# A change to a kernel

A Trainium2 kernel in Tile. Each change is traced through the code before it is run; then its result is given, and at the end why.

## The inputs

From the reference program:

~~~python
D_MODEL = 1024
BATCH = 1
SEQ = 512
DEPTH = 1
DEC_BATCH = 1
DEC_SEQ = 64
PAST_LEN = 128
CHUNK = 64
Q_BLOCK = 128
EPS = 1e-6
NEG = -1e30
D_MLSTM = D_MODEL
H_M = 4
DH_M = D_MLSTM // H_M
CONV_W = 4
H_A = 8
NOPE = 128
ROPE = 64
V_DIM = 128
Q_LORA = 384
KV_LORA = 256
D_ATT = H_A * V_DIM
ROPE_THETA = 10000.0
ATT_SCALE = (NOPE + ROPE) ** -0.5
SPLITS = (D_MLSTM, D_MLSTM, H_M, H_M, D_MLSTM, D_MLSTM, Q_LORA, KV_LORA, ROPE, D_ATT, D_MODEL, D_MODEL)
N_IN = D_MLSTM * 4 + H_M * 2 + Q_LORA + KV_LORA + ROPE + D_ATT + D_MODEL * 2
kernel_name = "mlstm_mla_gated_hybrid_stream_step"
_drawn_inputs = setup_inputs
def setup_inputs(seed: int = 0) -> dict:
    key = jax.random.key(seed)
    ks = jax.random.split(key, 32)
    f32 = jnp.float32
    def nrm(k, shape, scale):
        return jax.random.normal(k, shape, f32) * scale
    def gain(k, shape):
        return 1.0 + 0.02 * jax.random.normal(k, shape, f32)
    b_i = nrm(ks[0], (DEPTH, H_M), 0.1)
    b_f = jnp.linspace(3.0, 6.0, H_M, dtype=f32)[None, :] + nrm(ks[1], (DEPTH, H_M), 0.1)
    return {
        "x_prompt": nrm(ks[2], (BATCH, SEQ, D_MODEL), 1.0),
        "x_sample": nrm(ks[3], (DEC_BATCH, DEC_SEQ, D_MODEL), 1.0),
        "cache_ckv": nrm(ks[4], (DEPTH, DEC_BATCH, PAST_LEN, KV_LORA), 1.0),
        "cache_kr": nrm(ks[5], (DEPTH, DEC_BATCH, PAST_LEN, ROPE), 1.0),
        "state_conv": nrm(ks[6], (DEPTH, DEC_BATCH, CONV_W - 1, D_MLSTM), 1.0),
        "state_C": nrm(ks[7], (DEPTH, DEC_BATCH, H_M, DH_M, DH_M), 0.5),
        "state_n": nrm(ks[8], (DEPTH, DEC_BATCH, H_M, DH_M), 0.5),
        "state_m": nrm(ks[9], (DEPTH, DEC_BATCH, H_M), 1.0),
        "norm_g": gain(ks[10], (DEPTH, D_MODEL)),
        "w_in": nrm(ks[11], (DEPTH, D_MODEL, N_IN), D_MODEL ** -0.5),
        "b_if": jnp.concatenate([b_i, b_f], axis=-1),
        "conv_w": nrm(ks[12], (DEPTH, CONV_W, D_MLSTM), CONV_W ** -0.5),
        "conv_b": nrm(ks[13], (DEPTH, D_MLSTM), 0.02),
        "wq_m": nrm(ks[14], (DEPTH, H_M, DH_M, DH_M), DH_M ** -0.5),
        "wk_m": nrm(ks[15], (DEPTH, H_M, DH_M, DH_M), DH_M ** -0.5),
        "hnorm_g": gain(ks[16], (DEPTH, H_M, DH_M)),
        "qn_g": gain(ks[17], (DEPTH, Q_LORA)),
        "w_uq": nrm(ks[18], (DEPTH, Q_LORA, H_A * (NOPE + ROPE)), Q_LORA ** -0.5),
        "kvn_g": gain(ks[19], (DEPTH, KV_LORA)),
        "w_ukv": nrm(ks[20], (DEPTH, KV_LORA, H_A * (NOPE + V_DIM)), KV_LORA ** -0.5),
        "g_qn": gain(ks[21], (DEPTH, NOPE)),
        "g_qr": gain(ks[22], (DEPTH, ROPE)),
        "g_kn": gain(ks[23], (DEPTH, NOPE)),
        "g_kr": gain(ks[24], (DEPTH, ROPE)),
        "w_pm": nrm(ks[25], (DEPTH, D_MLSTM, D_MODEL), D_MLSTM ** -0.5),
        "w_pa": nrm(ks[26], (DEPTH, D_ATT, D_MODEL), D_ATT ** -0.5),
        "w_out": nrm(ks[27], (DEPTH, D_MODEL, D_MODEL), D_MODEL ** -0.5),
    }
def setup_inputs(seed=0):
    import zlib
    import numpy as np
    out = dict(_drawn_inputs(seed))
    spreads = {}
    factors = {'cache_kr': 3.616,
     'hnorm_g': 8.0,
     'qn_g': 8.0,
     'kvn_g': 2.88,
     'g_qn': 8.0,
     'g_qr': 8.0,
     'g_kn': 8.0}
    for name, (base, spread) in spreads.items():
        noise = np.random.default_rng([zlib.crc32(name.encode()), seed]).standard_normal(out[name].shape)
        drawn = base * np.exp(spread * noise) if base else spread * noise
        out[name] = __import__('jax').numpy.asarray(drawn.astype(out[name].dtype))
    for name, factor in factors.items():
        out[name] = (out[name] * factor).astype(out[name].dtype)
    return out
~~~

## The kernel

This version passes the check below. Parts that the changes do not touch are left out, as marked.

~~~python
from contextlib import ExitStack
import concourse.bass as bass
from concourse import mybir
from concourse._compat import with_exitstack
F32 = mybir.dt.float32
F32R = mybir.dt.float32r
BF16 = mybir.dt.bfloat16
AF = mybir.ActivationFunctionType
ALU = mybir.AluOpType
AX = mybir.AxisListType
P = 128
D = 1024
SEQ, DEC, PAST = 512, 64, 128
T = SEQ + DEC
TK = SEQ + PAST + DEC
TP = SEQ + P
H_M, DH = 4, 256
H_A, NOPE, ROPE, VD = 8, 128, 64, 128
QL, KL = 384, 256
QH = NOPE + ROPE
KB = D // P
EPS = 1e-6
NEG = -1e30
SCALE = float(QH) ** -0.5
HT = T // 2
START = "X0 A Q X1 C0 X2 B C1 S X3 X4 T0 L T1 T3 C3 C2 C4 T2 R T4 J"
PLAN = "G0 K0 Z0 H0 Z1 K1 H1 G2 G1 Z2 P0 H2 Z3 Z4 H3 G3 K2 P1 H4 G4 Z5 Z6 H5 G5 K3 Z7 P2 H6 H7 G6 G7 P3"
O_X, O_V, O_I, O_O, O_Z = 0, 1024, 2048, 2056, 3080
O_CQ, O_KV, O_ZA, O_GM, O_GA = 4104, 4488, 4808, 5832, 6856
TILES = [(0, 128), (128, 128), (256, 128), (384, 128), (512, 64)]
KTILES = [(0, 128), (128, 128), (256, 128), (384, 128), (512, 128), (640, 64)]
@with_exitstack
def layer(ctx: ExitStack, tc, A, O):
    nc = tc.nc
    act, dve, pool, pe, sp = nc.scalar, nc.vector, nc.gpsimd, nc.tensor, nc.sync
    PSUM = bass.MemoryType.PSUM
    def mkpool(es, name, bufs=1, **kw):
        return es.enter_context(tc.tile_pool(name=name, bufs=bufs, reuse_waits="tile", **kw))
# ... lines 39 to 47 left out
    def MM():
        return [pmm.tile([P, 512], F32, tag="mm", name="mm")[:, 0:HT] for _ in range(2)]
    def SA():
        return psa.tile([P, 512], F32, tag="sa", name="sa")
    def SK():
        return psk.tile([P, 512], F32, tag="sk", name="sk")
    HALVES = (slice(0, HT), slice(HT, T))
    ident = const.tile([P, P], F32, name="ident")
    sp.dma_start(ident, A["ident"])
    mhalf = const.tile([P, 8], F32, name="mhalf")
    dve.memset(mhalf, -0.5)
    def rsqrt_of(dst, ms, n):
        pool.tensor_tensor(dst, ms, mhalf[0:n, 0:dst.shape[-1]], op=ALU.pow)
    cols = const.tile([P, 82], F32, name="cols")
    gqn_c = const.tile([P, 1], F32, name="gqn_c")
    gkn_c = cols[:, 81:82]
    def load_cols(wp):
        rows = wp.tile([82, P], F32, name="rows")
        sp.dma_start(rows[0:24], A["state_conv"].rearrange("j (b p) -> (j b) p", p=P))
        sp.dma_start(rows[24:32], A["hnorm_g"].rearrange("h (e p) -> (h e) p", p=P))
        sp.dma_start(rows[32:64], A["conv_w"].rearrange("j (b p) -> (j b) p", p=P))
        sp.dma_start(rows[64:72], A["conv_b"].rearrange("o (b p) -> (o b) p", p=P))
        sp.dma_start(rows[72:80], A["state_n"].rearrange("h (e p) -> (h e) p", p=P))
        sp.dma_start(rows[80:81], A["g_qn"])
        sp.dma_start(rows[81:82], A["g_kn"])
        cps = SK()
        pe.transpose(cps[:, 0:82], rows, ident[0:82, 0:82])
        dve.tensor_copy(cols, cps[:, 0:82])
        dve.tensor_scalar(gqn_c, cols[:, 80:81], SCALE, None, ALU.mult)
    hhi = hpool.tile([P, KB, T], F32R, name="hhi")
    hlo = hpool.tile([P, KB, T], F32R, name="hlo")
    def split_of(hi, lo, src, eng=None):
        act.copy(hi, src)
        (eng or dve).tensor_tensor(lo, src, hi.bitcast(F32), op=ALU.subtract)
    def wload(srcs, nk, n, wp=None, unit=1024):
        wp = wp or wts
        shp = lambda t: t[:, 0:nk * n].rearrange("p (k c) -> p k c", k=nk)
        raw = shp(wts.tile([P, 6 * QH], F32, tag="raw", name="raw", bufs=2))
        o = 0
        for s in srcs:
            sp.dma_start(raw[:, o:o + s.shape[0] // P], s.rearrange("(k p) c -> p k c", p=P))
            o += s.shape[0] // P
        hi = shp(wp.tile([P, unit], F32R, tag="whi", name="whi", bufs=2))
        lo = shp(wp.tile([P, unit], F32R, tag="wlo", name="wlo", bufs=2))
        split_of(hi, lo, raw)
        return hi, lo
    def gemm_f(ps, w, x, nk, c0=0, k0=0):
        whi, wlo = w
        xhi, xlo = x
        trip = [(a, b, k) for a, b in ((whi, xhi), (whi, xlo), (wlo, xhi)) for k in range(nk)]
        for j, sl in enumerate(HALVES):
            for n, (a, b, k) in enumerate(trip):
                pe.matmul(ps[j], a[:, k0 + k, c0:c0 + P], b[:, k, sl], start=(n == 0), stop=(n == len(trip) - 1))
    def both(hs, ks):
        for i, x in enumerate((hhi, hlo)):
            pool.tensor_copy(hs[:, ks, i * DEC:(i + 1) * DEC], x[:, ks, SEQ:T].bitcast(F32))
    def gemm_s(out, ws, x, t0):
        trip = [(a[:, k], k0 + k) for k0, w in ws for a in w for k in range(a.shape[1])]
        for i, (a, k) in enumerate(trip):
            pe.matmul(out, x[:, k, t0:t0 + P], a, start=(i == 0), stop=(i == len(trip) - 1))
    def gemm_t(out, w, x, nk, t0, L, c0, n):
        whi, wlo = w
        xhi, xlo = x
        trip = [(a, b, k) for a, b in ((whi, xhi), (whi, xlo), (wlo, xhi)) for k in range(nk)]
        for i, (a, b, k) in enumerate(trip):
            pe.matmul(out, b[:, k, t0:t0 + L], a[:, k, c0:c0 + n],
                      start=(i == 0), stop=(i == len(trip) - 1))
    def fold(dst, ps):
        dve.tensor_copy(dst, ps[DEC:P])
        dve.tensor_tensor(dst, dst, ps[0:DEC], op=ALU.add)
    def fblock(wd, col, x):
        w = wload([wd[:, col:col + P]], KB, P)
        ps = MM()
        gemm_f(ps, w, x, KB)
        return ps
    hx = (hhi, hlo)
    acol = gp.tile([P, 5, 4], F32, name="acol")
    wst = gp.tile([P, 5, 4], F32, name="wst")
    emc = gp.tile([P, 5, 4], F32, name="emc")
    decB = gp.tile([P, 5, 4], F32, name="decB")
    gT = gp.tile([P, 2, 5, 4], F32, name="gT")
    dve.memset(gT[64:P, 0, 4], NEG)
    dve.memset(gT[64:P, 1, 4], 100.0)
    gscr = drm.tile([2, 20, P], F32, name="gscr")
    gmscr = drm.tile([KB, P, T], F32, name="gmscr")
    part = pp.tile([P, KB, T], F32, name="part")
    def gm_block(f, tg):
        z = fblock(A["w_in"], O_GM + f * P, hx)
        for j, sl in enumerate(HALVES):
            act.activation(tg[:, sl], z[j], AF.Tanh, scale=0.5)
        sp.dma_start(gmscr[f], tg)
    mla_es = ctx.enter_context(ExitStack())
    mp = mkpool(mla_es, "mla", side="right")
    cqhi = mp.tile([P, 3, T + DEC], F32R, name="cqhi")
    cqlo = mp.tile([P, 3, SEQ], F32R, name="cqlo")
    ckhi = mp.tile([P, 2, TK + DEC], F32R, name="ckhi")
    cklo = mp.tile([P, 2, TK - DEC], F32R, name="cklo")
    krhi = mp.tile([P, TK], F32R, name="krhi")
    krlo = mp.tile([P, TK], F32R, name="krlo")
    cgq = mp.tile([P, 5, ROPE], F32, name="cgq")
    sgq = mp.tile([P, 5, ROPE], F32, name="sgq")
    with ExitStack() as es:
        s0 = mkpool(es, "start0", side="right")
        s1 = mkpool(es, "start", side="right")
        sw = mkpool(es, "startw", side="right")
        s2 = mkpool(es, "start2", side="right")
        nB = s0.tile([P, D], F32, tag="nB", name="nB", bufs=1)
        ones = s0.tile([P, P], F32, name="ones")
        dve.memset(ones, 1.0)
        small = {}
        for name, n in (("qn_g", QL), ("kvn_g", KL), ("g_kr", ROPE), ("g_qr", ROPE), ("b_if", 8)):
            small[name] = s0.tile([P, n], F32, name=name + "_b")
        wrm = s2.tile([P, P], BF16, name="wrm")
        dve.memset(wrm, 0.0)
        wps = SK()
        for _ in range(60):
            pe.matmul(wps[:, 0:P], wrm, wrm, start=True, stop=True)
        cos2 = s2.tile([P, 5, ROPE], F32, name="cos2")
        sin2 = s2.tile([P, 5, ROPE], F32, name="sin2")
        cgk = s2.tile([P, 5, ROPE], F32, name="cgk")
        sgk = s2.tile([P, 5, ROPE], F32, name="sgk")
        gq = s2.tile([P, ROPE], F32, name="gq")
        def load_small():
            for name in list(small)[1:]:
                sp.dma_start(small[name], A[name].rearrange("o d -> (o d)").partition_broadcast(P))
            for tb, src in ((cos2, A["cos2"]), (sin2, A["sin2"])):
                sp.dma_start(tb, src)
            pool.tensor_scalar(gq, small["g_qr"], SCALE, None, ALU.mult)
            for cg, sg, g in ((cgk, sgk, small["g_kr"]), (cgq, sgq, gq)):
                pool.tensor_tensor(cg, cos2, g.unsqueeze(1).broadcast_to([P, 5, ROPE]), op=ALU.mult)
                for a, b in ((0, 32), (32, 0)):
                    pool.tensor_tensor(sg[:, :, a:a + 32], sin2[:, :, a:a + 32],
                                       g[:, b:b + 32].unsqueeze(1).broadcast_to([P, 5, 32]), op=ALU.mult)
        NKV = KL + ROPE
        wB = [sw.tile([P, KB, NKV + 8], F32R, name=f"wB{i}") for i in range(2)]
        wA = [sw.tile([P, KB, QL], F32R, name=f"wA{i}") for i in range(2)]
        hs = s2.tile([P, KB, P], F32R, name="hs")
        rif = s2.tile([P, KB, 8], F32, name="rif")
        def load_a():
            for k0 in range(0, KB, 2):
                raw = (part.rearrange("p f t -> p (f t)")[:, k0 * QL:(k0 + 2) * QL].rearrange("p (k c) -> p k c", k=2) if k0 < 6
                       else s1.tile([P, 2, QL], F32, tag="rawA", name="rawA", bufs=2))
                sp.dma_start(raw, A["w_in"][k0 * P:(k0 + 2) * P, O_CQ:O_CQ + QL].rearrange("(k p) c -> p k c", p=P))
                split_of(wA[0][:, k0:k0 + 2], wA[1][:, k0:k0 + 2], raw)
        def load_b():
            sp.dma_start(rif, A["w_in"][:, O_I:O_I + 8].rearrange("(k p) c -> p k c", p=P))
            split_of(wB[0][:, :, NKV:], wB[1][:, :, NKV:], rif)
            for k0 in range(0, KB, 2):
                raw = s1.tile([P, 2, QL], F32, tag="rawA", name="rawA", bufs=2)
                rv = raw[:, :, 0:NKV]
                sp.dma_start(rv, A["w_in"][k0 * P:(k0 + 2) * P, O_KV:O_KV + NKV].rearrange("(k p) c -> p k c", p=P))
                split_of(wB[0][:, k0:k0 + 2, 0:NKV], wB[1][:, k0:k0 + 2, 0:NKV], rv)
        def rope_t(dst, xr, cg, sg, n, L, eng):
            t = s2.tile([P, ROPE], F32, tag="rt", name="rt", bufs=2)
            eng.tensor_tensor(t[0:L, 0:32], xr[0:L, 32:64], sg[0:L, n, 0:32], op=ALU.mult)
            eng.tensor_tensor(t[0:L, 32:64], xr[0:L, 0:32], sg[0:L, n, 32:64], op=ALU.mult)
            eng.tensor_tensor(dst, xr[0:L], cg[0:L, n], op=ALU.mult)
            eng.tensor_tensor(dst, dst, t[0:L], op=ALU.add)
        def x_tile(n):
            t0, L = TILES[n]
            xt = s1.tile([P, D], F32, tag="xt", name="xt", bufs=3)
            sp.dma_start(xt[0:L], A["x_prompt"][t0:t0 + L] if n < 4 else A["x_sample"])
            if n == 0:
                sp.dma_start(nB, A["norm_g"].rearrange("o d -> (o d)").partition_broadcast(P))
            st = s1.tile([P, 8], F32, tag="st", name="st", bufs=3)
            xs = s1.tile([P, D], F32, tag="xs", name="xs", bufs=1)
            act.activation(xs[0:L], xt[0:L], AF.Square, scale=D ** -0.5, accum_out=st[0:L, 0:1])
            dve.tensor_scalar(st[0:L, 1:2], st[0:L, 0:1], EPS, None, ALU.add)
            rsqrt_of(st[0:L, 2:3], st[0:L, 1:2], L)
            dve.scalar_tensor_tensor(xs[0:L], xt[0:L], st[0:L, 2:3], nB[0:L], ALU.mult, ALU.mult)
            for q in range(2):
                ps = SA()
                for k in range(4):
                    kk = 4 * q + k
                    pe.transpose(ps[:, k * P:(k + 1) * P], xs[:, kk * P:(kk + 1) * P], ident)
                pv = ps.rearrange("p (k t) -> p k t", k=4)[:, :, 0:L]
                qk = slice(4 * q, 4 * q + 4)
# ... lines 225 to 227 left out
        def cq_tile(n):
            t0, L = TILES[n]
            ps = SK()
            cq = ps[0:L, 0:QL]
            cqn = s2.tile([P, QL], F32, tag="cqn", name="cqn", bufs=2)
            if n < 4:
                gemm_t(cq, wA, hx, KB, t0, L, 0, QL)
            else:
                gemm_s(ps[:, 0:QL], [(0, wA)], hs, 0)
                cq = cqn[0:L]
                fold(cq, ps[:, 0:QL])
            sq = s2.tile([P, QL], F32, tag="sq", name="sq", bufs=1)
            s4 = s2.tile([P, 2], F32, tag="s4", name="s4", bufs=2)
            act.activation(sq[0:L], cq, AF.Square, scale=QL ** -0.5, accum_out=s4[0:L, 0:1])
            dve.tensor_scalar(s4[0:L, 1:2], s4[0:L, 0:1], EPS, None, ALU.add)
            rsqrt_of(s4[0:L, 1:2], s4[0:L, 1:2], L)
            dve.scalar_tensor_tensor(cqn[0:L], cq, s4[0:L, 1:2], small["qn_g"][0:L], ALU.mult, ALU.mult)
            ps = SA()
            for k in range(3):
                pe.transpose(ps[:, k * P:(k + 1) * P], cqn[:, k * P:(k + 1) * P], ident)
            pv = ps.rearrange("p (k t) -> p k t", k=4)[:, 0:3, 0:L]
            split_of(cqhi[:, :, t0:t0 + L], cqlo[:, :, t0:t0 + L] if n < 4 else cqhi[:, :, T:], pv)
        def ck_tile(n):
            t0, L = TILES[n]
            ps = SK()
            if n < 4:
                gemm_t(ps[0:L, 0:NKV + 8], wB, hx, KB, t0, L, 0, NKV + 8)
            else:
                gemm_s(ps[:, 0:NKV + 8], [(0, wB)], hs, 0)
                pn = s2.tile([P, QL], F32, tag="cqn", name="cqn", bufs=2)
                fold(pn[0:L, 0:NKV + 8], ps[:, 0:NKV + 8])
                ps = pn
            ck, kr = ps[0:L, 0:KL], ps[0:L, KL:NKV]
            sq = s2.tile([P, QL], F32, tag="sq", name="sq", bufs=1)
            s4 = s2.tile([P, 4], F32, tag="s5", name="s5", bufs=2)
            act.activation(sq[0:L, 0:KL], ck, AF.Square, scale=KL ** -0.5, accum_out=s4[0:L, 0:1])
            act.activation(sq[0:L, 0:ROPE], kr, AF.Square, scale=ROPE ** -0.5, accum_out=s4[0:L, 1:2])
            dve.tensor_scalar(s4[0:L, 2:4], s4[0:L, 0:2], EPS, None, ALU.add)
            rsqrt_of(s4[0:L, 2:4], s4[0:L, 2:4], L)
            ckn = s2.tile([P, KL], F32, tag="ckn", name="ckn", bufs=2)
            dve.scalar_tensor_tensor(ckn[0:L], ck, s4[0:L, 2:3], small["kvn_g"][0:L], ALU.mult, ALU.mult)
            krn = s2.tile([P, ROPE], F32, tag="krn", name="krn", bufs=2)
            dve.tensor_scalar(krn[0:L], kr, s4[0:L, 3:4], None, ALU.mult)
            dve.tensor_tensor(gT[0:L, :, n], ps[0:L, NKV:NKV + 8].rearrange("p (a b) -> p a b", a=2),
                              small["b_if"][0:L].rearrange("p (a b) -> p a b", a=2), op=ALU.add)
            kro = s2.tile([P, 2, ROPE], F32, tag="kro", name="kro", bufs=2)
            rope_t(kro[0:L, 0], krn, cgk, sgk, n, L, pool)
# ... lines 275 to 282 left out
        def latent(ckn, kro, kt0, L):
            ps = SA()
            for k in range(2):
                pe.transpose(ps[:, k * P:(k + 1) * P], ckn[:, k * P:(k + 1) * P], ident)
            pe.transpose(ps[:, 2 * P:3 * P], kro.rearrange("p a b -> p (a b)"), ident)
            pv = ps.rearrange("p (k t) -> p k t", k=4)[:, 0:2, 0:L]
            split_of(ckhi[:, :, kt0:kt0 + L], cklo[:, :, kt0:kt0 + L] if L == P else ckhi[:, :, TK:], pv)
            split_of(krhi[:, kt0:kt0 + L], krlo[:, kt0:kt0 + L], ps[:, 2 * P:2 * P + L])
        def gates():
            gw = s0.tile([P, D], F32, tag="nB", name="gwork", bufs=1)
            g = gw[:, 7 * P:7 * P + 120].rearrange("p (a b) -> p a b", a=6)
            def gt(i):
                return g[:, i].rearrange("p (t h) -> p t h", t=5)
# ... lines 296 to 312 left out
            for q in range(2):
                pe.transpose(ps[0:20, q * P:(q + 1) * P], gT[:, q].rearrange("p t h -> p (t h)"), ident)
            dve.tensor_copy(gr[:, 2:4], ps[0:20, 0:2 * P].rearrange("p (a b) -> p a b", a=2))
            dve.tensor_tensor_scan(bb, ones[0:20], nM, 0.0, ALU.mult, ALU.add)
            dve.tensor_tensor(aa, lm, bb, op=ALU.subtract)
            dve.tensor_tensor_scan(lm, aa, aa, -3.0e38, ALU.max, ALU.max)
            ps = SA()
            pe.transpose(ps[0:1, 0:20], bb[:, P - 1:P], ident[0:20, 0:20])
            pe.transpose(ps[0:1, 32:52], lm[:, P - 1:P], ident[0:20, 0:20])
            rw = gp.tile([1, 6, 20], F32, name="mrows")
            bl, ml, m0, mx, mo, de = (rw[:, i] for i in range(6))
            dve.tensor_copy(bl, ps[0:1, 0:20])
            dve.tensor_copy(ml, ps[0:1, 32:52])
            dve.memset(m0[:, 0:4], 0.0)
            sp.dma_start(m0[:, 16:20], A["state_m"])
            for c in range(5):
                s = slice(4 * c, 4 * c + 4)
# ... lines 330 to 336 left out
            ps = SA()
            pe.matmul(ps[:, 0:20], ones[0:1], de, start=True, stop=True)
            pe.transpose(ps[0:20, 32:33], m0, ident[0:1, 0:1])
            pe.transpose(ps[0:20, 34:35], mx, ident[0:1, 0:1])
            mc = gw[0:20, 7 * P + 120:7 * P + 122]
            act.activation(decB.rearrange("p t h -> p (t h)"), ps[:, 0:20], AF.Exp)
# ... lines 343 to 349 left out
            ps = SA()
            for q, srow in enumerate((aa, ast, nm)):
                pe.transpose(ps[:, 20 * q:20 * q + 20], srow, ident[0:20, 0:20])
            pv = ps[:, 0:60].rearrange("p (q t h) -> p q t h", q=3, t=5)
            dve.tensor_copy(acol, pv[:, 0])
            act.activation(wst, pv[:, 1], AF.Exp)
            act.activation(emc, pv[:, 2], AF.Exp)
        def past():
            pk = s2.tile([P, KL], F32, tag="ckn", name="ckn", bufs=2)
            sp.dma_start(pk, A["cache_ckv"])
            pr = s2.tile([P, 2, ROPE], F32, tag="kro", name="kro", bufs=2)
            for a in range(2):
                sp.dma_start(pr[:, a], A["cache_kr"])
            latent(pk, pr, SEQ, PAST)
        def load_q():
            sp.dma_start(small["qn_g"], A["qn_g"].rearrange("o d -> (o d)").partition_broadcast(P))
        steps = {"Q": load_q, "X": x_tile, "A": load_a, "S": load_small, "B": load_b, "L": lambda: load_cols(s2), "C": cq_tile,
                 "T": ck_tile, "R": past, "J": gates,
                 "G": lambda f: gm_block(f, s1.tile([P, D], F32, tag="xt", name="tg", bufs=3)[:, 0:T])}
        for tok in START.split():
            steps[tok[0]](*(int(a) for a in tok[1:]))
    with ExitStack() as es:
        hap = mkpool(es, "ha", side="right")
# ... lines 373 to 376 left out
        def q_tile(wq, n, qT, qrT):
            t0, L = TILES[n]
            ps = SK()
            qs = ap.tile([P, 2, QH], F32, tag="qs", name="qs", bufs=2)
            pv = ps[:, 0:2 * QH].rearrange("p (h c) -> p h c", h=2)
# ... lines 382 to 387 left out
            r4 = ap.tile([P, 4], F32, tag="r4", name="r4", bufs=3)
            sq = ap.tile([P, NOPE], F32, tag="sq", name="sq", bufs=1)
            for hh in range(2):
                act.activation(sq[0:L], qs[0:L, hh, 0:NOPE], AF.Square, scale=NOPE ** -0.5, accum_out=r4[0:L, hh:hh + 1])
                act.activation(sq[0:L, 0:ROPE], qs[0:L, hh, NOPE:], AF.Square, scale=ROPE ** -0.5, accum_out=r4[0:L, 2 + hh:3 + hh])
            dve.tensor_scalar(r4[0:L], r4[0:L], EPS, None, ALU.add)
            rsqrt_of(r4[0:L], r4[0:L], L)
            qr = ap.tile([P, 2, ROPE], F32, tag="qr", name="qr", bufs=1)
# ... lines 396 to 399 left out
            t = ap.tile([P, 2, ROPE], F32, tag="rt", name="rt", bufs=1)
            for a, b in ((0, 32), (32, 0)):
                pool.tensor_tensor(t[0:L, :, a:a + 32], xr[0:L, :, b:b + 32],
                                   sgq[0:L, n, a:a + 32].unsqueeze(1).broadcast_to([L, 2, 32]), op=ALU.mult)
            pool.tensor_tensor(qr[0:L], xr[0:L], cgq[0:L, n].unsqueeze(1).broadcast_to([L, 2, ROPE]), op=ALU.mult)
            pool.tensor_tensor(qr[0:L], qr[0:L], t[0:L], op=ALU.add)
            q2 = ap.tile([P, 2, 2, ROPE], F32R, tag="q2", name="q2", bufs=1)
            dve.tensor_copy(q2[0:L, :, 0], qr[0:L])
            dve.tensor_tensor(q2[0:L, :, 1], qr[0:L], q2[0:L, :, 0].bitcast(F32), op=ALU.subtract)
            yield
            ps2 = SK()
            for hh in range(2):
                pe.transpose(ps2[:, hh * P:(hh + 1) * P], qs[:, hh, 0:NOPE], ident)
                pe.transpose(ps2[:, (2 + hh) * P:(3 + hh) * P], q2[:, hh].rearrange("p s c -> p (s c)").bitcast(F32), ident)
            for hh in range(2):
                act.activation(qT[hh][:, t0:t0 + L], ps2[:, hh * P:hh * P + L], AF.Copy, scale=gqn_c)
            dve.tensor_copy(qrT[:, :, t0:t0 + L], ps2.rearrange("p (k t) -> p k t", k=4)[:, 2:4, 0:L])
            yield
        def k_tile(wk, n, kT, v):
            t0, L = KTILES[n]
            ps = SK()
            pv = ps.rearrange("p (h c) -> p h c", h=2)
            kn = ap.tile([P, 2, NOPE], F32, tag="kn", name="kn", bufs=2)
# ... lines 423 to 430 left out
            r2 = ap.tile([P, 2], F32, tag="r2", name="r2", bufs=3)
            sq = ap.tile([P, NOPE], F32, tag="sq", name="sq", bufs=1)
# ... lines 433 to 438 left out
            yield
            ps2 = SK()
            for hh in range(2):
                pe.transpose(ps2[:, hh * P:(hh + 1) * P], kn[:, hh], ident)
            for hh in range(2):
                act.activation(kT[hh][:, t0:t0 + L], ps2[:, hh * P:hh * P + L], AF.Copy, scale=gkn_c)
            yield
        pt5 = aq.tile([P, 2 * P], F32, name="pt5")
        pool.memset(pt5[:, PAST + DEC:2 * P], 0.0)
        def soft(ps, L, n, pt=None):
            pt = aq.tile([P, n], F32, tag=f"P{n}", name=f"P{n}", bufs=1) if pt is None else pt
            sc = ap.tile([P, 4], F32, tag="sc", name="sc", bufs=4)
            dve.tensor_reduce(sc[0:L, 0:1], ps, AX.X, ALU.max, negate=True)
            act.activation(pt[0:L, 0:n], ps, AF.Exp, bias=sc[0:L, 0:1], accum_out=sc[0:L, 1:2])
            dve.reciprocal(sc[0:L, 2:3], sc[0:L, 1:2])
            dve.tensor_scalar(pt[0:L, 0:n], pt[0:L, 0:n], sc[0:L, 2:3], 0.5, ALU.mult, ALU.mult)
            return pt
        def z_block(h):
            z = fblock(A["w_in"], O_ZA + h * P, hx)
            za = aq.tile([P, T], F32, tag="za", name="za", bufs=2)
            for j, sl in enumerate(HALVES):
                act.activation(za[:, sl], z[j], AF.Tanh, scale=0.5)
                dve.scalar_tensor_tensor(za[:, sl], za[:, sl], 1.0, z[j], ALU.add, ALU.mult)
            return za
        def head(hh, qT, qrT, kT, v, za, ha):
            pts = []
            for i in range(4):
                n, q0 = P * (i + 1), P * i
                ps = SA()
                pe.matmul(ps[:, 0:n], qT[hh][:, q0:q0 + P], kT[hh][:, 0:n], start=True, stop=False)
                for kr in (krhi, krlo):
                    pe.matmul(ps[:, 0:n], qrT[:, hh, q0:q0 + P], kr[:, 0:n], start=False, stop=(kr is krlo))
# ... lines 471 to 473 left out
            nk = PAST + DEC
            pe.matmul(ps[:, 0:nk], qT[hh][:, SEQ:TP], kT[hh][:, SEQ:TK], start=True, stop=False)
            for kr in (krhi, krlo):
                pe.matmul(ps[:, 0:nk], qrT[:, hh, SEQ:TP], kr[:, SEQ:TK], start=False, stop=(kr is krlo))
            soft(ps[:, 0:nk], P, nk, pt5[:, 0:nk])
            pT = aq.tile([P, 10 * P], F32, tag="pT", name="pT", bufs=1)
# ... lines 480 to 492 left out
            pTs = aq.tile([P, 2, DEC], F32, tag="pTs", name="pTs", bufs=1)
# ... lines 494 to 503 left out
        def kq(p):
            qT = [aq.tile([P, TP], F32, tag="qT", name="qT", bufs=4) for _ in range(2)]
            qrT = aq.tile([P, 2, TP], F32R, tag="qrT", name="qrT", bufs=2)
# ... lines 507 to 509 left out
            kT = [ak.tile([P, TK], F32, tag="kT", name="kT", bufs=4) for _ in range(2)]
            v = ak.tile([P, 6, 2, VD], F32, tag="v", name="v", bufs=2)
# ... lines 512 to 523 left out
        def proj_a(p, ha):
            for c in range(2):
                w = wload([A["w_pa"][2 * P * p:2 * P * (p + 1), 512 * c:512 * (c + 1)]], 2, 512)
                for e in range(4):
                    f = 4 * c + e
                    ps = MM()
                    gemm_f(ps, w, ha, 2, c0=e * P)
                    for j, sl in enumerate(HALVES):
                        if p == 0:
                            act.copy(part[:, f, sl], ps[j])
                        else:
                            dve.tensor_tensor(part[:, f, sl], part[:, f, sl], ps[j], op=ALU.add)
        tens, zas, has = {}, {}, {}
        for tok in PLAN.split():
# ... lines 538 to 540 left out
            elif kind == "G":
                gm_block(i, aq.tile([P, T], F32, tag="tg", name="tg", bufs=1))
            elif kind == "Z":
                zas[i] = z_block(i)
            elif kind == "H":
                if i % 2 == 0:
                    has[i // 2] = [hap.tile([P, 2, T], F32R, tag=f"ha{k}", name=f"ha{k}", bufs=1) for k in range(2)]
# ... lines 548 to 551 left out
    def ga_block(f, wp):
        tg = wp.tile([P, T], F32, tag="tg", name="tg", bufs=1)
        z = fblock(A["w_in"], O_GA + f * P, hx)
        for j, sl in enumerate(HALVES):
            act.activation(tg[:, sl], z[j], AF.Tanh, scale=0.5)
        dve.scalar_tensor_tensor(part[:, f], tg, 1.0, part[:, f], ALU.add, ALU.mult)
    NP = 3 + T + 3
    DV = DH + 2
    with ExitStack() as es:
        lp = mkpool(es, "mlstm", side="right")
        hmp = mkpool(es, "hm", side="right")
        hmhi = hmp.tile([P, KB, T], F32R, name="hmhi")
        hmlo = hmp.tile([P, KB, T], F32R, name="hmlo")
        mask = lp.tile([P, P], F32, name="mask")
        pool.memset(mask, 0.0)
        pool.affine_select(mask, mask, pattern=[[1, P]], compare_op=ALU.is_ge, fill=NEG, base=0, channel_multiplier=-1)
        stash = lp.tile([P, 2, 3, KB], F32, name="stash")
        nstash = lp.tile([P, 2, H_M, 2], F32, name="nstash")
# ... lines 570 to 572 left out
        def conv_block(b, uhi, ulo, e):
            ps = fblock(A["w_in"], O_X + b * P, hx)
            xp = lp.tile([P, NP], F32, tag="xp", name="xp", bufs=1)
# ... lines 576 to 582 left out
            W = NP - 3
            acc = lp.tile([P, W], F32, tag="acc", name="acc", bufs=2)
# ... lines 585 to 587 left out
            th = lp.tile([P, W], F32, tag="th", name="th", bufs=1)
# ... lines 589 to 592 left out
        def v_block(b, va, e):
            ps = fblock(A["w_in"], O_V + b * P, hx)
            vf = lp.tile([P, TP], F32, tag="vf", name="vf", bufs=1)
# ... lines 596 to 606 left out
        def gate_block(b, gate, e):
            ps = fblock(A["w_in"], O_O + b * P, hx)
            to = lp.tile([P, T], F32, tag="to", name="to", bufs=1)
            for j, sl in enumerate(HALVES):
                act.activation(to[:, sl], ps[j], AF.Tanh, scale=0.5)
            ps = fblock(A["w_in"], O_Z + b * P, hx)
            tz = lp.tile([P, T], F32, tag="tz", name="tz", bufs=1)
            for j, sl in enumerate(HALVES):
                act.activation(tz[:, sl], ps[j], AF.Tanh, scale=0.5)
                dve.scalar_tensor_tensor(tz[:, sl], tz[:, sl], 1.0, ps[j], ALU.add, ALU.mult)
            dve.scalar_tensor_tensor(gate[:, e], to, 1.0, tz, ALU.add, ALU.mult)
        def mhead(h):
            uhi = lp.tile([P, 2, T], F32R, tag="uhi", name="uhi", bufs=1)
            ulo = lp.tile([P, 2, T], F32R, tag="ulo", name="ulo", bufs=1)
            for e in range(2):
                conv_block(2 * h + e, uhi, ulo, e)
            gate = lp.tile([P, 2, T], F32, tag="gate", name="gate", bufs=2)
            for e in range(2):
                gate_block(2 * h + e, gate, e)
            hgB = lp.tile([P, DH], F32, tag="hgB", name="hgB", bufs=2)
            sp.dma_start(hgB, A["hnorm_g"][h].partition_broadcast(P))
            pool.tensor_scalar(hgB, hgB, 0.25, None, ALU.mult)
            va = [lp.tile([P, 5, DV], F32R, tag=f"va{i}", name=f"va{i}", bufs=1) for i in range(2)]
# ... lines 630 to 635 left out
            qf = lp.tile([P, 2, TP], F32, tag="qf", name="qf", bufs=1)
            kf = lp.tile([P, 2, TP], F32, tag="kf", name="kf", bufs=1)
# ... lines 638 to 646 left out
            E = lp.tile([P, 5, P], F32, tag="E", name="E", bufs=1)
            wi = lp.tile([P, 5, P], F32, tag="wi", name="wi", bufs=1)
            sp.dma_start(E, gs[0, h].partition_broadcast(P))
            sp.dma_start(wi, gs[1, h].partition_broadcast(P))
            for c in range(5):
                dve.scalar_tensor_tensor(E[:, c], E[:, c], acol[:, c, h:h + 1], mask, ALU.add, ALU.add)
            act.activation(E, E, AF.Exp)
            tm = lp.tile([P, 2, T], F32, tag="tm", name="tm", bufs=1)
            Chl = [lp.tile([P, 2, DV], F32R, tag=f"C{i}", name=f"C{i}", bufs=1) for i in range(2)]
            C = {}
            def three(out, a, b, first, last):
                for i, (x, y) in enumerate(((a[0], b[0]), (a[0], b[1]), (a[1], b[0]))):
                    pe.matmul(out, x, y, start=(first and i == 0), stop=(last and i == 2))
            for c in (4, 0, 1, 2, 3):
# ... lines 661 to 663 left out
                if c in (0, 4):
                    C[s] = lp.tile([P, 2, DV], F32, tag="Cf", name="Cf", bufs=2)
# ... lines 666 to 670 left out
                if inter:
                    split_of(Chl[0], Chl[1], Cc)
                ps = SK()
                for e in range(2):
                    pe.matmul(ps[0:L, 0:L], kf[:, e, t0:t0 + L], qf[:, e, t0:t0 + L], start=(e == 0), stop=(e == 1))
                SE = lp.tile([P, P], F32, tag="SE", name="SE", bufs=2)
                dve.tensor_tensor(SE[0:L, 0:L], ps[0:L, 0:L], E[0:L, c, 0:L], op=ALU.mult)
                SEs = [lp.tile([P, P], F32R, tag=f"SE{i}", name=f"SE{i}", bufs=2) for i in range(2)]
                split_of(SEs[0][0:L, 0:L], SEs[1][0:L, 0:L], SE[0:L, 0:L])
                if inter:
                    qi = lp.tile([P, 2, P], F32, tag="qi", name="qi", bufs=1)
                    pool.tensor_tensor(qi[:, :, 0:L], qf[:, :, t0:t0 + L],
                                       wi[:, c, 0:L].unsqueeze(1).broadcast_to([P, 2, L]), op=ALU.mult)
                    qis = [lp.tile([P, 2, P], F32R, tag=f"qi{i}", name=f"qi{i}", bufs=1) for i in range(2)]
                    split_of(qis[0][:, :, 0:L], qis[1][:, :, 0:L], qi[:, :, 0:L], pool)
                ps = SK()
                for e in range(2):
                    pe.transpose(ps[0:L, e * P:(e + 1) * P], kf[:, e, t0:t0 + L], ident)
                kw = [lp.tile([P, DH], F32R, tag=f"kw{i}", name=f"kw{i}", bufs=2 - i) for i in range(2)]
                ws = wst[0:L, c, h:h + 1]
                act.activation(kw[0][0:L], ps[0:L, 0:DH], AF.Copy, scale=ws)
                dve.scalar_tensor_tensor(kw[1][0:L], ps[0:L, 0:DH], ws, kw[0][0:L].bitcast(F32), ALU.mult, ALU.subtract)
                nd = SA()
                three(nd[0:L, 0:DV], [x[0:L, 0:L] for x in SEs], [x[0:L, c] for x in va], True, not inter)
                if inter:
                    for e in range(2):
                        three(nd[0:L, 0:DV], [x[:, e, 0:L] for x in qis], [x[:, e] for x in Chl], False, e == 1)
                for e in range(2):
                    dc = SK()
                    three(dc[:, 0:DV], [x[0:L, e * P:(e + 1) * P] for x in kw], [x[0:L, c] for x in va], True, True)
                    if inter:
                        dve.scalar_tensor_tensor(Cc[:, e], Cc[:, e], decB[:, c, h:h + 1], dc[:, 0:DV], ALU.mult, ALU.add)
                    else:
                        dve.tensor_copy(Cc[:, e], dc[:, 0:DV])
                sc = lp.tile([P, 8], F32, tag="sc", name="sc", bufs=3)
                hn = lp.tile([P, DH], F32, tag="hn", name="hn", bufs=2)
# ... lines 707 to 715 left out
                for e in range(2):
                    pe.transpose(ps[:, e * P:e * P + L], hn[0:L, e * P:(e + 1) * P], ident[0:L, 0:L])
                n = TILES[c][1]
                dve.tensor_tensor(tm[:, :, t0:t0 + n], ps.rearrange("p (k t) -> p k t", k=4)[:, 0:2, 0:n],
                                  gate[:, :, t0:t0 + n], op=ALU.mult)
            for s, dst in ((0, Cp), (1, Cs)):
                sp.dma_start(dst[h], C[s][:, :, 0:DH])
                dve.tensor_copy(nstash[:, s, h], C[s][:, :, DH])
            split_of(hmhi[:, 2 * h:2 * h + 2], hmlo[:, 2 * h:2 * h + 2], tm)
# ... lines 725 to 728 left out
        for f in range(1, KB):
            ga_block(f, lp)
        ps = SK()
        pe.transpose(ps[0:48, 0:P], stash.rearrange("p s j b -> p (s j b)"), ident)
        pe.transpose(ps[0:16, P:2 * P], nstash.rearrange("p s h e -> p (s h e)"), ident)
        orow = lp.tile([48, P], F32, name="orow")
        nrow = lp.tile([16, P], F32, name="nrow")
# ... lines 736 to 740 left out
        hs = lp.tile([P, 2 * T], F32R, tag="uhi", name="hs", bufs=1)[:, 0:KB * P].rearrange("p (k t) -> p k t", k=KB)
        for f in range(KB):
            tg = lp.tile([P, NP if f % 3 == 0 else NP - 3], F32, tag=("xp", "th", "acc")[f % 3], name="tgm", bufs=2 if f % 3 == 2 else 1)[:, 0:T]
            sp.dma_start(tg, gmscr[f])
            ps = fblock(A["w_pm"], f * P, (hmhi, hmlo))
            mt = lp.tile([P, 5, P], F32, tag="E" if f % 2 else "wi", name="mt", bufs=1).rearrange("p a b -> p (a b)")[:, 0:T]
            for j, sl in enumerate(HALVES):
                dve.scalar_tensor_tensor(mt[:, sl], tg[:, sl], 1.0, ps[j], ALU.add, ALU.mult)
            dve.tensor_tensor(mt, mt, part[:, f], op=ALU.add)
            split_of(hhi[:, f], hlo[:, f], mt)
            both(hs, slice(f, f + 1))
        NB = 256
        for nb in range(D // NB):
            cs = slice(nb * NB, (nb + 1) * NB)
            w = [wload([A["w_out"][0:512, cs]], 4, NB)]
            raw = lp.tile([P, 4, NB], F32, tag="gate", name="wraw", bufs=2)
            sp.dma_start(raw, A["w_out"][512:D, cs].rearrange("(k p) c -> p k c", p=P))
            hi = lp.tile([P, 4, NB], F32R, tag=("qf", "kf")[nb % 2], name="whi2", bufs=1)
            lo = lp.tile([P, 4, NB], F32R, tag=("tm", "ulo")[nb % 2], name="wlo2", bufs=1)
            split_of(hi, lo, raw)
            w.append((hi, lo))
            for n, (t0, L) in enumerate(TILES):
                xt = lp.tile([P, NB], F32, tag="kw0", name="xr", bufs=2)
                src = A["x_prompt"][t0:t0 + L] if n < 4 else A["x_sample"]
                dst = O["y_p"][t0:t0 + L] if n < 4 else O["y_s"]
                sp.dma_start(xt[0:L], src[:, cs])
                ps = SK() if n % 2 else SA()
                y = lp.tile([P, NB], F32, tag="hn", name="y", bufs=2)
                if n == 4:
                    gemm_s(ps[:, 0:NB], [(0, w[0]), (4, w[1])], hs, 0)
                    dve.scalar_tensor_tensor(xt[0:L], ps[DEC:P, 0:NB], 0.5, xt[0:L], ALU.mult, ALU.add)
                else:
                    trip = [(x, u, i, k) for u in range(2) for x, i in ((hhi, 0), (hhi, 1), (hlo, 0)) for k in range(4)]
                    for q, (x, u, i, k) in enumerate(trip):
                        pe.matmul(ps[0:L, 0:NB], x[:, 4 * u + k, t0:t0 + L], w[u][i][:, k], start=(q == 0), stop=(q == len(trip) - 1))
                dve.scalar_tensor_tensor(y[0:L], ps[0:L, 0:NB], 0.5, xt[0:L], ALU.mult, ALU.add)
                sp.dma_start(dst[:, cs], y[0:L])
_IN = {
    "x_prompt": (512, 1024), "x_sample": (64, 1024), "cache_ckv": (128, 256), "cache_kr": (128, 64),
    "state_conv": (3, 1024), "state_C": (1024, 256), "state_n": (4, 256), "state_m": (1, 4),
    "norm_g": (1, 1024), "w_in": (1024, 7880), "b_if": (1, 8), "conv_w": (4, 1024), "conv_b": (1, 1024),
    "wq_m": (4, 256, 256), "wk_m": (4, 256, 256), "hnorm_g": (4, 256), "qn_g": (1, 384), "w_uq": (384, 1536),
    "kvn_g": (1, 256), "w_ukv": (256, 2048), "g_qn": (1, 128), "g_qr": (1, 64), "g_kn": (1, 128), "g_kr": (1, 64),
    "w_pm": (1024, 1024), "w_pa": (1024, 1024), "w_out": (1024, 1024),
}
_OUT = [
    ("y_p", (512, 1024), (1, 512, 1024)), ("y_s", (64, 1024), (1, 64, 1024)),
    ("ckv_p", (512, 256), (1, 1, 512, 256)), ("kr_p", (512, 64), (1, 1, 512, 64)),
    ("conv_p", (3, 1024), (1, 1, 3, 1024)), ("C_p", (1024, 256), (1, 1, 4, 256, 256)),
# ... lines 790 to 794 left out
def kernel(**inputs):
    import numpy as np
    import concourse.bacc as _bacc
    import concourse.tile as _tile
    from concourse.bass_utils import run_bass_kernel_spmd as _run
    nc = _bacc.Bacc("TRN2", target_bir_lowering=False, num_devices=1, dynamic_dma_scratch_size=1024)
    arrays, A, O = {}, {}, {}
    def add(name, a):
        arrays["in_" + name] = a
        A[name] = nc.dram_tensor("in_" + name, a.shape, F32, kind="ExternalInput").ap()
    for name, shape in _IN.items():
        add(name, np.ascontiguousarray(inputs[name]).reshape(shape))
    half = ROPE // 2
    inv = np.power(np.float32(10000.0), -np.arange(half, dtype=np.float32) / np.float32(half)).astype(np.float32)
    pos = np.concatenate([np.arange(SEQ), PAST + np.arange(P)]).astype(np.float32)
    ang = pos[:, None] * inv[None, :]
    cos, sin = np.cos(ang).astype(np.float32), np.sin(ang).astype(np.float32)
    lay = lambda a: np.ascontiguousarray(a.reshape(5, P, ROPE).transpose(1, 0, 2))
    add("cos2", lay(np.concatenate([cos, cos], axis=1)))
    add("sin2", lay(np.concatenate([-sin, sin], axis=1)))
    add("ident", np.eye(P, dtype=np.float32))
    for name, shape, _ in _OUT:
        O[name] = nc.dram_tensor("out_" + name, shape, F32, kind="ExternalOutput").ap()
    with _tile.TileContext(nc, schedule_with_timeline_sim=True) as tc:
        layer(tc, A, O)
    r = _run(nc, [arrays], core_ids=[0])
    return tuple(r.results[0]["out_" + name].reshape(full) for name, _, full in _OUT)
~~~

## The check

Each version is built for the chip and then run in the instruction-level simulator with its race detector on. The run must end, and the outputs must be finite and agree with the reference within bounds. A version can fail by a data race, a semaphore race, a deadlock, NaN or inf, wrong values, a read of memory that it has not written, or a refusal by the build. The simulator fills memory that was never written with NaN and refuses most reads of bytes that still belong to an earlier tile. Tile gives a tile its slot at its first write; tiles of one tag take their slots in the order in which the code first writes them, while other ready work may be reordered; a deadlock over slots is found when the kernel is built. The race detector takes semaphore waits and drains, with what follows from them, as order. Queue order serves between TensorE's matmuls and transposes, except in the row-tile case below; on another engine it does not order a compute instruction's write after an earlier compute instruction's read, whatever the distance. It also counts as data races, when nothing orders them, two engines on one PSUM bank and 32-partition quadrant, reads included; two matmuls from different row tiles of one tiling mode into one bank and quadrant; and two Pool instructions in which different Q7 cores both read or both write the same 16 partitions, the cores being counted from each operand's start partition. A wait on an engine's compute instruction covers its earlier compute instructions. Most reads of SBUF or PSUM bytes last written under another tensor's name are refused, padding included.

## Change 1, to the kernel above

~~~diff
--- before.py
+++ after.py
@@ -19,11 +19,12 @@
 QL, KL = 384, 256
 QH = NOPE + ROPE
 KB = D // P
+NVEC = D + QL + KL + 2 * ROPE + 8
 EPS = 1e-6
 NEG = -1e30
 SCALE = float(QH) ** -0.5
 HT = T // 2
-START = "X0 A Q X1 C0 X2 B C1 S X3 X4 T0 L T1 T3 C3 C2 C4 T2 R T4 J"
+START = "X0 V X1 A C0 C1 B X2 S T0 X3 T1 X4 L C2 T2 C3 T3 C4 T4 R J"
 PLAN = "G0 K0 Z0 H0 Z1 K1 H1 G2 G1 Z2 P0 H2 Z3 Z4 H3 G3 K2 P1 H4 G4 Z5 Z6 H5 G5 K3 Z7 P2 H6 H7 G6 G7 P3"
 O_X, O_V, O_I, O_O, O_Z = 0, 1024, 2048, 2056, 3080
 O_CQ, O_KV, O_ZA, O_GM, O_GA = 4104, 4488, 4808, 5832, 6856
@@ -53,7 +54,6 @@
         return psk.tile([P, 512], F32, tag="sk", name="sk")
     HALVES = (slice(0, HT), slice(HT, T))
     ident = const.tile([P, P], F32, name="ident")
-    sp.dma_start(ident, A["ident"])
     mhalf = const.tile([P, 8], F32, name="mhalf")
     dve.memset(mhalf, -0.5)
     def rsqrt_of(dst, ms, n):
@@ -63,13 +63,7 @@
     gkn_c = cols[:, 81:82]
     def load_cols(wp):
         rows = wp.tile([82, P], F32, name="rows")
-        sp.dma_start(rows[0:24], A["state_conv"].rearrange("j (b p) -> (j b) p", p=P))
-        sp.dma_start(rows[24:32], A["hnorm_g"].rearrange("h (e p) -> (h e) p", p=P))
-        sp.dma_start(rows[32:64], A["conv_w"].rearrange("j (b p) -> (j b) p", p=P))
-        sp.dma_start(rows[64:72], A["conv_b"].rearrange("o (b p) -> (o b) p", p=P))
-        sp.dma_start(rows[72:80], A["state_n"].rearrange("h (e p) -> (h e) p", p=P))
-        sp.dma_start(rows[80:81], A["g_qn"])
-        sp.dma_start(rows[81:82], A["g_kn"])
+        sp.dma_start(rows, A["rows"])
         cps = SK()
         pe.transpose(cps[:, 0:82], rows, ident[0:82, 0:82])
         dve.tensor_copy(cols, cps[:, 0:82])
@@ -154,24 +148,32 @@
         nB = s0.tile([P, D], F32, tag="nB", name="nB", bufs=1)
         ones = s0.tile([P, P], F32, name="ones")
         dve.memset(ones, 1.0)
-        small = {}
+        smallB = s0.tile([P, NVEC - D], F32, name="smallB")
+        small, o = {}, 0
         for name, n in (("qn_g", QL), ("kvn_g", KL), ("g_kr", ROPE), ("g_qr", ROPE), ("b_if", 8)):
-            small[name] = s0.tile([P, n], F32, name=name + "_b")
+            small[name] = smallB[:, o:o + n]
+            o += n
+        vec = s2.tile([1, NVEC], F32, name="vec")
+        def load_vec():
+            sp.dma_start(vec, A["vec"])
+            sp.dma_start(ident, A["ident"])
+            for o, n, dst in ((0, 512, nB[:, 0:512]), (512, 512, nB[:, 512:D]), (D, 512, smallB[:, 0:512]),
+                              (D + 512, NVEC - D - 512, smallB[:, 512:])):
+                ps = SK()
+                pe.matmul(ps[:, 0:n], ones[0:1], vec[:, o:o + n], start=True, stop=True)
+                dve.tensor_copy(dst, ps[:, 0:n])
         wrm = s2.tile([P, P], BF16, name="wrm")
         dve.memset(wrm, 0.0)
         wps = SK()
-        for _ in range(60):
+        for _ in range(24):
             pe.matmul(wps[:, 0:P], wrm, wrm, start=True, stop=True)
-        cos2 = s2.tile([P, 5, ROPE], F32, name="cos2")
-        sin2 = s2.tile([P, 5, ROPE], F32, name="sin2")
+        cs2 = s2.tile([P, 2, 5, ROPE], F32, name="cs2")
+        cos2, sin2 = cs2[:, 0], cs2[:, 1]
         cgk = s2.tile([P, 5, ROPE], F32, name="cgk")
         sgk = s2.tile([P, 5, ROPE], F32, name="sgk")
         gq = s2.tile([P, ROPE], F32, name="gq")
         def load_small():
-            for name in list(small)[1:]:
-                sp.dma_start(small[name], A[name].rearrange("o d -> (o d)").partition_broadcast(P))
-            for tb, src in ((cos2, A["cos2"]), (sin2, A["sin2"])):
-                sp.dma_start(tb, src)
+            sp.dma_start(cs2, A["cs2"])
             pool.tensor_scalar(gq, small["g_qr"], SCALE, None, ALU.mult)
             for cg, sg, g in ((cgk, sgk, small["g_kr"]), (cgq, sgq, gq)):
                 pool.tensor_tensor(cg, cos2, g.unsqueeze(1).broadcast_to([P, 5, ROPE]), op=ALU.mult)
@@ -207,8 +209,6 @@
             t0, L = TILES[n]
             xt = s1.tile([P, D], F32, tag="xt", name="xt", bufs=3)
             sp.dma_start(xt[0:L], A["x_prompt"][t0:t0 + L] if n < 4 else A["x_sample"])
-            if n == 0:
-                sp.dma_start(nB, A["norm_g"].rearrange("o d -> (o d)").partition_broadcast(P))
             st = s1.tile([P, 8], F32, tag="st", name="st", bufs=3)
             xs = s1.tile([P, D], F32, tag="xs", name="xs", bufs=1)
             act.activation(xs[0:L], xt[0:L], AF.Square, scale=D ** -0.5, accum_out=st[0:L, 0:1])
@@ -361,9 +361,7 @@
             for a in range(2):
                 sp.dma_start(pr[:, a], A["cache_kr"])
             latent(pk, pr, SEQ, PAST)
-        def load_q():
-            sp.dma_start(small["qn_g"], A["qn_g"].rearrange("o d -> (o d)").partition_broadcast(P))
-        steps = {"Q": load_q, "X": x_tile, "A": load_a, "S": load_small, "B": load_b, "L": lambda: load_cols(s2), "C": cq_tile,
+        steps = {"V": load_vec, "X": x_tile, "A": load_a, "S": load_small, "B": load_b, "L": lambda: load_cols(s2), "C": cq_tile,
                  "T": ck_tile, "R": past, "J": gates,
                  "G": lambda f: gm_block(f, s1.tile([P, D], F32, tag="xt", name="tg", bufs=3)[:, 0:T])}
         for tok in START.split():
@@ -777,10 +775,10 @@
                 sp.dma_start(dst[:, cs], y[0:L])
 _IN = {
     "x_prompt": (512, 1024), "x_sample": (64, 1024), "cache_ckv": (128, 256), "cache_kr": (128, 64),
-    "state_conv": (3, 1024), "state_C": (1024, 256), "state_n": (4, 256), "state_m": (1, 4),
-    "norm_g": (1, 1024), "w_in": (1024, 7880), "b_if": (1, 8), "conv_w": (4, 1024), "conv_b": (1, 1024),
-    "wq_m": (4, 256, 256), "wk_m": (4, 256, 256), "hnorm_g": (4, 256), "qn_g": (1, 384), "w_uq": (384, 1536),
-    "kvn_g": (1, 256), "w_ukv": (256, 2048), "g_qn": (1, 128), "g_qr": (1, 64), "g_kn": (1, 128), "g_kr": (1, 64),
+    "state_C": (1024, 256), "state_m": (1, 4),
+    "w_in": (1024, 7880),
+    "wq_m": (4, 256, 256), "wk_m": (4, 256, 256), "hnorm_g": (4, 256), "w_uq": (384, 1536),
+    "w_ukv": (256, 2048),
     "w_pm": (1024, 1024), "w_pa": (1024, 1024), "w_out": (1024, 1024),
 }
 _OUT = [
@@ -810,8 +808,10 @@
     ang = pos[:, None] * inv[None, :]
     cos, sin = np.cos(ang).astype(np.float32), np.sin(ang).astype(np.float32)
     lay = lambda a: np.ascontiguousarray(a.reshape(5, P, ROPE).transpose(1, 0, 2))
-    add("cos2", lay(np.concatenate([cos, cos], axis=1)))
-    add("sin2", lay(np.concatenate([-sin, sin], axis=1)))
+    add("cs2", np.stack([lay(np.concatenate([cos, cos], axis=1)), lay(np.concatenate([-sin, sin], axis=1))], axis=1))
+    given = lambda names: [np.asarray(inputs[name]) for name in names]
+    add("rows", np.concatenate([a.reshape(-1, P) for a in given(("state_conv", "hnorm_g", "conv_w", "conv_b", "state_n", "g_qn", "g_kn"))]))
+    add("vec", np.concatenate([a.reshape(1, -1) for a in given(("norm_g", "qn_g", "kvn_g", "g_kr", "g_qr", "b_if"))], axis=1))
     add("ident", np.eye(P, dtype=np.float32))
     for name, shape, _ in _OUT:
         O[name] = nc.dram_tensor("out_" + name, shape, F32, kind="ExternalOutput").ap()
~~~

### Trace

1. The diff, hunk by hunk.
   - Constants: `NVEC` is added and `START` is reordered. "Q" goes, and "V" comes second, after "X0".
   - `ident`: its DMA leaves the top of `layer`. The const tile itself stays.
   - `load_cols`: seven DMAs into `rows` [82, 128] become one from `A["rows"]`.
   - Start block: one tile `smallB` [128, 776] in s0 replaces five tiles. `vec` [1, 1800] in s2 is new. `load_vec` writes `vec` and `ident` by DMA, and `nB` and `smallB` through four "sk" PSUM tiles. Warm-up matmuls drop from 60 to 24. `cs2` [128, 2, 5, 64] replaces `cos2` and `sin2`.
   - `load_small`: the broadcasts go, and one DMA fills `cs2`.
   - `x_tile`: the `nB` DMA under `if n == 0` goes.
   - `load_q` goes, and `steps` gains "V".
   - `_IN` loses the names that are now packed, except `hnorm_g`. `cs2`, `rows` and `vec` are added on the host.

2. `NVEC`. 1024 + 384 + 256 + 2*64 + 8 = 1800. The host order is norm_g 1024, qn_g 384, kvn_g 256, g_kr 64, g_qr 64, b_if 8, which totals 1800. `smallB` is 1800 - 1024 = 776 wide, and the name loop gives offsets 0, 384, 640, 704, 768, ending at 776. The order of names matches the host's, so the packing agrees.

3. `rows`. The host pieces reshaped to width 128 give state_conv 3*1024/128 = 24, hnorm_g 8, conv_w 32, conv_b 8, state_n 8, g_qn 1 and g_kn 1, which is 82. The removed DMAs had row ranges 0:24, 24:32, 32:64, 64:72, 72:80, 80 and 81. Same order and same bounds. `cols[:, 80:81]` and `cols[:, 81:82]` still pick g_qn and g_kn.

4. `load_vec` as instructions. The first trip is o=0, n=512: `pe.matmul(ps[:, 0:n], ones[0:1], vec[:, o:o + n])`. Stationary is [1, 128], moving is [1, 512], output is 128 x 512 fp32 = 2 KiB, one bank. The third trip is o=1024, n=512 into `smallB[:, 0:512]`. The last is o=1536, n=1800-1024-512=264, with vec columns 1536:1800 into `smallB[:, 512:]`, 776-512=264 wide. Operands start at partition 0 and are both F32. Every group is one matmul with `start=True`, which clears the bank's bits and overwrites, as the Trainium skill's PSUM page gives for the first matmul of a group. `dve.tensor_copy` reads one PSUM operand and writes SBUF. `ones` has its `dve.memset` earlier in the code. These instructions are legal, and each reads bytes written earlier in the code.

5. Space in the start block, per partition. Does `vec`, at 7200 bytes, still fit?
   - hhi and hlo 36864; wts 9216 + 8192 + 8192 = 25600; part 18432.
   - mla: 7680 + 6144 + 6144 + 5120 + 2816 + 2816 + 1280 + 1280 = 33280.
   - s0: 4096 + 512 + 3104 = 7712. sw: 2*10496 + 2*12288 = 45568.
   - s1: 6144 + 12288 + 96 + 4096 = 22624.
   - s2: about 19248 + 7200 = 26448. const and gp: about 1850.
   - The total is 218378 bytes. Active SBUF is 229376, less the small scratch set by `dynamic_dma_scratch_size=1024`. About 10 KB remain among printed tiles; any hidden tiles in ck_tile cannot be counted. No overflow is shown.

6. `cs2`. The host stacks two [128, 5, 64] arrays on axis 1, giving [128, 2, 5, 64], the tile's shape. `cos2, sin2 = cs2[:, 0], cs2[:, 1]` each have shape [128, 5, 64]. S comes before T0, the first `rope_t`. Its readers follow its DMA.

7. The order of calls. `for tok in START.split(): steps[tok[0]](...)` calls plain functions in string order, and `x_tile` is invoked directly. Under the new string, the first call is `x_tile(0)` and the second is `load_vec()`. Which tiles filled by `load_vec` does `x_tile(0)` read?
   - `dve.scalar_tensor_tensor(xs[0:L], xt[0:L], st[0:L, 2:3], nB[0:L], ALU.mult, ALU.mult)` reads all 1024 columns of `nB` on 128 partitions.
   - `pe.transpose(ps[:, k * P:(k + 1) * P], xs[:, kk * P:(kk + 1) * P], ident)` reads `ident`, eight times.

8. Who writes `nB` before that read? Before the change it was the DMA under `if n == 0` inside `x_tile`, ahead of the multiply. That DMA is deleted. The only remaining early writers are the two `dve.tensor_copy(dst, ps[:, 0:n])` in `load_vec`, traced after all of X0. Between the `nB` tile call and the X0 call stand only tile calls, memsets of `ones` and `wrm`, and the warm-up matmuls into `wps`; none writes `nB`. The left-out lines of x_tile (225 to 227) come after the multiply and the transposes, so they cannot supply it.

9. Who writes `ident`? The old `sp.dma_start(ident, A["ident"])` preceded everything, and the new one is inside `load_vec`. X0's eight transposes therefore also read it unwritten.

10. Could the scheduler move `load_vec` ahead of X0's reads? Dependencies follow the traced order: a write to `nB` traced after a read is a write-after-read and must wait for that read. The copies in `load_vec` are held behind X0's multiply, and the `ident` DMA behind X0's transposes. Reordering of ready work does not reverse them. `nB` also has no slot until its first write, which lies after its first read. The fault holds on every schedule.

11. Remaining order. X1 follows V, C0 and C1 follow A, and T0 follows B and S. X4 precedes C4 and T4, the readers of `hs`. L, R and J keep valid predecessors, and `gwork` takes the `nB` slot after X4's last read. Nothing wrong there. `state_n`, `conv_w`, `conv_b` and `state_conv` leave `A`; printed lines use them only in the old `load_cols`, and hidden ones cannot be judged.

12. Weighing. The packing, shapes, PSUM use and printed space hold. The fault met first is X0's multiply reading `nB` before any write, certain on every schedule; X0's transposes then read `ident` unwritten. An unwritten read is reported as such or appears as NaN from never-written memory; the read itself is the first thing the check would meet. The forecast is a read of memory that was never written.

Verdict before the run: it reads memory that it has not written, or goes out of bounds (chance of passing: 3 in 100).

### Result

The version read memory that it had not written, or went out of bounds.

~~~text
RuntimeError: Attempt to read data for sbuf tensor nB_121 (id: 26) accessed memory that's uninitialized
~~~

## Trying a fix

Steps 7 to 10 found this fault. The message's `nB_121` is the tile `nB`, read in X0's multiply before `load_vec` writes it; step 9's `ident` is the same slip. Running V before X0 supplies both, with every packed load kept.

~~~diff
--- before.py
+++ after.py
@@ -25,5 +25,5 @@
 SCALE = float(QH) ** -0.5
 HT = T // 2
-START = "X0 V X1 A C0 C1 B X2 S T0 X3 T1 X4 L C2 T2 C3 T3 C4 T4 R J"
+START = "V X0 X1 A C0 C1 B X2 S T0 X3 T1 X4 L C2 T2 C3 T3 C4 T4 R J"
 PLAN = "G0 K0 Z0 H0 Z1 K1 H1 G2 G1 Z2 P0 H2 Z3 Z4 H3 G3 K2 P1 H4 G4 Z5 Z6 H5 G5 K3 Z7 P2 H6 H7 G6 G7 P3"
 O_X, O_V, O_I, O_O, O_Z = 0, 1024, 2048, 2056, 3080
~~~

With V first, the copies into `nB` and the DMA into `ident` are traced before X0 reads either, so both reads wait for their data. V itself needs only `ones`, whose memset is earlier. No tile is added, and the failing version already passed the build, so space is unlikely to fail. The remaining risk is a fault that the first one hid: a left-out reader, or partial tiles such as `cqn` and `ckn` in the new order of C and T. Chance of passing: 88 in 100.

The patched version passed the check.

The run confirms that with V first the build, the race detector and the outputs pass. It was not run on a chip. The patch cures the fault and keeps the change's packed loads; it gives up placing X0's `xt` DMA ahead of those of `vec` and `ident` in the traced order. Calling `load_vec()` inside `x_tile` after that DMA when `n == 0`, with V dropped from `START`, would keep that order; it is untested.

## Why change 1 failed

The deciding rule is how Tile tracks dependencies: it keeps the traced order of a read and a write of the same bytes of a tile, so a later write cannot feed an earlier read. The order of calls that the `steps` loop makes is that traced order.

Before the change, `x_tile` issued the `nB` DMA itself ahead of its multiply, and the `ident` DMA stood at the top of `layer`, so `ident` was written first under any order in `START`, and `nB` under any order that puts X0 before the other X steps.

A chip would be harmed too: by the code, the first token tile would be scaled by leftover SBUF bytes and transposed against an unloaded identity. Not run on a chip.

The trace in hindsight. The forecast was right. Steps 7 to 10 decided it, and they hold. Recounted: `NVEC` 1800, `smallB` 776 wide, 82 rows, last piece 264 columns, and the step 5 sum 218378 of 229376 bytes. Step 5 left possible hidden tiles in `ck_tile` open and step 11 left hidden uses of dropped inputs open; since the message comes from a run, the build evidently accepted both, and the patched version passed with them unchanged. The `ident` fault of step 9 is real in the code but was not reached by the message. The patched version removes it with the same swap, so no run showed it alone.

To carry over. When a change moves loads out of a step function into a separately scheduled step, walk the step string from its first token and confirm that each moved tile, here `nB` and `ident`, is written before the first step that reads it.
